# Separate PSUM banks for the last expert's down projection, and its scatter-add split into two column halves

A Trainium2 kernel in raw Bass, reviewed for correctness before it was run.

## The reference

~~~python
import math
import jax, jax.numpy as jnp
from jax import lax
import numpy as np
D_MODEL = 2048
BATCH = 1
SEQ = 128
DEPTH = 1
DEC_BATCH = 1
DEC_SEQ = 512
PAST_LEN = 128
GRID_W = 64
N_HEADS = 12
HEAD_DIM = 128
D_ATTN = N_HEADS * HEAD_DIM
D_SSM = 512
SSM_GROUP = 16
N_GROUPS = D_SSM // SSM_GROUP
STATE_DIM = 64
D_MIX = D_ATTN + D_SSM
D_IN = 3 * D_ATTN + D_SSM
WIN_H = 8
WIN_W = 16
Q_COL_BLOCK = 16
K_COL_BLOCK = 32
N_COL_BLOCKS = GRID_W // Q_COL_BLOCK
CTX_Q_BLOCK = 128
N_EXPERTS = 16
EXPERT_FF = 1024
CAPACITY_FACTOR = 2
EPS = 1e-6
NEG_INF = -1e30
kernel_name = "hymba_natten_s5_ec_diffusion_step"
def rmsnorm(x, g):
    xf = x.astype(jnp.float32)
    y = xf * lax.rsqrt(jnp.mean(xf * xf, axis=-1, keepdims=True) + EPS)
    return (y * g.astype(jnp.float32)).astype(x.dtype)
def adaln(cond, w_ada, b_ada):
    m = jax.nn.silu(cond) @ w_ada + b_ada
    return jnp.split(m[:, None, :], 6, axis=-1)
def modulate(x, shift, scale):
    return x * (1 + scale) + shift
def mixer_inputs(h, p):
    B, L, _ = h.shape
    z = h @ p['w_in']
    q = rmsnorm(z[..., :D_ATTN].reshape(B, L, N_HEADS, HEAD_DIM), p['q_norm'])
    k = rmsnorm(z[..., D_ATTN:2 * D_ATTN].reshape(B, L, N_HEADS, HEAD_DIM), p['k_norm'])
    v = z[..., 2 * D_ATTN:3 * D_ATTN].reshape(B, L, N_HEADS, HEAD_DIM)
    u = z[..., 3 * D_ATTN:]
    return q, k, v, u
def context_attention(q, k, v):
    B, L, H, dh = q.shape
    nb = L // CTX_Q_BLOCK
    qb = jnp.moveaxis(q.reshape(B, nb, CTX_Q_BLOCK, H, dh), 1, 0)
    scale = HEAD_DIM ** -0.5
    def block(qi):
        s = jnp.einsum('bqhd,bkhd->bhqk', qi, k).astype(jnp.float32) * scale
        pr = jax.nn.softmax(s, axis=-1).astype(v.dtype)
        return jnp.einsum('bhqk,bkhd->bqhd', pr, v)
    o = lax.map(block, qb)
    return jnp.moveaxis(o, 0, 1).reshape(B, L, H * dh)
def _col_tables():
    j = np.arange(N_COL_BLOCKS)
    k_start = np.clip(j * Q_COL_BLOCK - WIN_W // 2, 0, GRID_W - K_COL_BLOCK)
    key_cols = k_start[:, None] + np.arange(K_COL_BLOCK)[None, :]
    q_cols = j[:, None] * Q_COL_BLOCK + np.arange(Q_COL_BLOCK)[None, :]
    cs = np.clip(q_cols - WIN_W // 2, 0, GRID_W - WIN_W)
    kc = key_cols[:, None, :]
    mask = (kc >= cs[..., None]) & (kc < cs[..., None] + WIN_W)
    dc_idx = np.clip(kc - q_cols[..., None], -(WIN_W - 1), WIN_W - 1) + (WIN_W - 1)
    return key_cols, mask, dc_idx
def neighbourhood_attention(q, k, v, k_ctx, v_ctx, rpb):
    B, L, H, dh = q.shape
    rows = L // GRID_W
    kh = min(WIN_H, rows)
    key_cols, col_mask, dc_idx = _col_tables()
    qg = q.reshape(B, rows, N_COL_BLOCKS, Q_COL_BLOCK, H, dh)
    kg = k.reshape(B, rows, GRID_W, H, dh)
    vg = v.reshape(B, rows, GRID_W, H, dh)
    rpb_cols = rpb[:, :, dc_idx]
    mask = jnp.asarray(col_mask)[:, :, None, :]
    scale = HEAD_DIM ** -0.5
    n_loc = kh * K_COL_BLOCK
    def row_block(r):
        rs = jnp.clip(r - kh // 2, 0, rows - kh)
        kr = lax.dynamic_slice_in_dim(kg, rs, kh, axis=1)[:, :, key_cols]
        vr = lax.dynamic_slice_in_dim(vg, rs, kh, axis=1)[:, :, key_cols]
        qr = lax.dynamic_index_in_dim(qg, r, axis=1, keepdims=False)
        s_loc = jnp.einsum('bjqhd,bijkhd->bhjqik', qr, kr).astype(jnp.float32) * scale
        dr_idx = rs + jnp.arange(kh) - r + (WIN_H - 1)
        bias = jnp.transpose(rpb_cols[:, dr_idx], (0, 2, 3, 1, 4))
        s_loc = jnp.where(mask, s_loc + bias.astype(jnp.float32), NEG_INF)
        s_loc = s_loc.reshape(B, H, N_COL_BLOCKS, Q_COL_BLOCK, n_loc)
        s_ctx = jnp.einsum('bjqhd,bkhd->bhjqk', qr, k_ctx).astype(jnp.float32) * scale
        pr = jax.nn.softmax(jnp.concatenate([s_loc, s_ctx], axis=-1), axis=-1).astype(v.dtype)
        p_loc = pr[..., :n_loc].reshape(B, H, N_COL_BLOCKS, Q_COL_BLOCK, kh, K_COL_BLOCK)
        o = (jnp.einsum('bhjqik,bijkhd->bjqhd', p_loc, vr)
             + jnp.einsum('bhjqk,bkhd->bjqhd', pr[..., n_loc:], v_ctx))
        return o.reshape(B, GRID_W, H * dh)
    o = lax.map(row_block, jnp.arange(rows))
    return jnp.moveaxis(o, 0, 1).reshape(B, L, H * dh)
def ssm_discretize(p):
    a = lax.complex(p['ssm_a_re'].astype(jnp.float32), p['ssm_a_im'].astype(jnp.float32))
    dt = jnp.exp(p['ssm_log_dt'].astype(jnp.float32))[..., None]
    a_bar = jnp.exp(a * dt)
    b = lax.complex(p['ssm_b_re'].astype(jnp.float32), p['ssm_b_im'].astype(jnp.float32))
    b_bar = ((a_bar - 1) / a)[..., None] * b
    return a_bar, b_bar
def _ssm_combine(e1, e2):
    a1, b1 = e1
    a2, b2 = e2
    return a1 * a2, a2 * b1 + b2
def ssm_scan(uc, a_bar, b_bar, reverse):
    bu = jnp.einsum('blgc,gpc->blgp', uc, b_bar)
    a = jnp.broadcast_to(a_bar[None, None], (1, uc.shape[1]) + a_bar.shape)
    return lax.associative_scan(_ssm_combine, (a, bu), axis=1, reverse=reverse)
def s5_states(u, p, h0):
    B, L, _ = u.shape
    a_bar, b_bar = ssm_discretize(p)
    uc = u.astype(jnp.float32).reshape(B, L, N_GROUPS, SSM_GROUP).astype(jnp.complex64)
    hs = []
    for direction in range(2):
        a_cum, h = ssm_scan(uc, a_bar[direction], b_bar[direction], reverse=(direction == 1))
        if h0 is not None:
            h = h + a_cum * h0[:, direction][:, None]
        hs.append(h)
    return hs
def s5_readout(hs, u, p):
    B, L, _ = u.shape
    c = lax.complex(p['ssm_c_re'].astype(jnp.float32), p['ssm_c_im'].astype(jnp.float32))
    uf = u.astype(jnp.float32)
    y = p['ssm_d'].astype(jnp.float32) * uf
    for direction in range(2):
        y = y + jnp.einsum('blgp,gcp->blgc', hs[direction], c[direction]).real.reshape(B, L, D_SSM)
    g = jax.nn.gelu(y)
    out = g * jax.nn.sigmoid(g @ p['w_glu'].astype(jnp.float32) + p['b_glu'].astype(jnp.float32))
    return out.astype(u.dtype)
def expert_choice_ffn(x, p):
    B, L, D = x.shape
    cap = CAPACITY_FACTOR * L // N_EXPERTS
    aff = jax.nn.softmax((x @ p['w_router']).astype(jnp.float32), axis=-1)
    g, idx = lax.top_k(jnp.swapaxes(aff, 1, 2), cap)
    bidx = jnp.arange(B)[:, None, None]
    xs = x[bidx, idx]
    h = (jax.nn.silu(jnp.einsum('becd,edf->becf', xs, p['w_gate']))
         * jnp.einsum('becd,edf->becf', xs, p['w_up']))
    y = jnp.einsum('becf,efd->becd', h, p['w_down']) * g[..., None].astype(x.dtype)
    return jnp.zeros_like(x).at[bidx, idx].add(y)
def context_layer(x, mod, p):
    sh1, sc1, g1, sh2, sc2, g2 = mod
    h = modulate(rmsnorm(x, p['norm1']), sh1, sc1)
    q, k, v, u = mixer_inputs(h, p)
    attn = context_attention(q, k, v)
    hs = s5_states(u, p, None)
    finals = jnp.stack([hs[0][:, -1], hs[1][:, 0]], axis=1)
    ssm = s5_readout(hs, u, p)
    x = x + g1 * (jnp.concatenate([attn, ssm], axis=-1) @ p['w_out'])
    h = modulate(rmsnorm(x, p['norm2']), sh2, sc2)
    x = x + g2 * expert_choice_ffn(h, p)
    return x, k, v, finals
def latent_layer(x, mod, k_ctx, v_ctx, h0, p):
    sh1, sc1, g1, sh2, sc2, g2 = mod
    h = modulate(rmsnorm(x, p['norm1']), sh1, sc1)
    q, k, v, u = mixer_inputs(h, p)
    attn = neighbourhood_attention(q, k, v, k_ctx, v_ctx, p['rpb'])
    ssm = s5_readout(s5_states(u, p, h0), u, p)
    x = x + g1 * (jnp.concatenate([attn, ssm], axis=-1) @ p['w_out'])
    h = modulate(rmsnorm(x, p['norm2']), sh2, sc2)
    x = x + g2 * expert_choice_ffn(h, p)
    return x
def setup_inputs(seed: int = 0) -> dict:
    key = jax.random.key(seed)
    ks = jax.random.split(key, 32)
    f32 = jnp.float32
    def nrm(k, shape, s):
        return jax.random.normal(k, shape, f32) * s
    G, P = N_GROUPS, STATE_DIM
    n = jnp.arange(P, dtype=f32)
    return {
        "x_prompt": nrm(ks[0], (BATCH, SEQ, D_MODEL), 1.0),
        "x_sample": nrm(ks[1], (DEC_BATCH, DEC_SEQ, D_MODEL), 1.0),
        "cache_k": nrm(ks[2], (DEC_BATCH, DEPTH, PAST_LEN, N_HEADS, HEAD_DIM), 1.0),
        "cache_v": nrm(ks[3], (DEC_BATCH, DEPTH, PAST_LEN, N_HEADS, HEAD_DIM), 1.0),
        "state_ssm_re": nrm(ks[4], (DEC_BATCH, DEPTH, 2, G, P), 0.5),
        "state_ssm_im": nrm(ks[5], (DEC_BATCH, DEPTH, 2, G, P), 0.5),
        "c": nrm(ks[6], (DEC_BATCH, D_MODEL), 1.0),
        "c_ctx": nrm(ks[7], (D_MODEL,), 1.0),
        "w_ada": nrm(ks[8], (DEPTH, D_MODEL, 6 * D_MODEL), 0.5 * D_MODEL ** -0.5),
        "b_ada": nrm(ks[9], (DEPTH, 6 * D_MODEL), 0.02),
        "norm1_g": 1.0 + nrm(ks[10], (DEPTH, D_MODEL), 0.02),
        "norm2_g": 1.0 + nrm(ks[11], (DEPTH, D_MODEL), 0.02),
        "w_in": nrm(ks[12], (DEPTH, D_MODEL, D_IN), D_MODEL ** -0.5),
        "q_norm_g": 1.0 + nrm(ks[13], (DEPTH, HEAD_DIM), 0.02),
        "k_norm_g": 1.0 + nrm(ks[14], (DEPTH, HEAD_DIM), 0.02),
        "rel_pos_bias": nrm(ks[15], (DEPTH, N_HEADS, 2 * WIN_H - 1, 2 * WIN_W - 1), 0.5),
        "ssm_a_re": -0.5 + nrm(ks[16], (DEPTH, 2, G, P), 0.01),
        "ssm_a_im": math.pi * n + nrm(ks[17], (DEPTH, 2, G, P), 0.01),
        "ssm_log_dt": jax.random.uniform(ks[18], (DEPTH, 2, G), f32, math.log(0.001), math.log(0.1)),
        "ssm_b_re": nrm(ks[19], (DEPTH, 2, G, P, SSM_GROUP), SSM_GROUP ** -0.5),
        "ssm_b_im": nrm(ks[20], (DEPTH, 2, G, P, SSM_GROUP), SSM_GROUP ** -0.5),
        "ssm_c_re": nrm(ks[21], (DEPTH, 2, G, SSM_GROUP, P), P ** -0.5),
        "ssm_c_im": nrm(ks[22], (DEPTH, 2, G, SSM_GROUP, P), P ** -0.5),
        "ssm_d": nrm(ks[23], (DEPTH, D_SSM), 0.5),
        "w_glu": nrm(ks[24], (DEPTH, D_SSM, D_SSM), D_SSM ** -0.5),
        "b_glu": nrm(ks[25], (DEPTH, D_SSM), 0.02),
        "w_out": nrm(ks[26], (DEPTH, D_MIX, D_MODEL), D_MIX ** -0.5),
        "w_router": nrm(ks[27], (DEPTH, D_MODEL, N_EXPERTS), D_MODEL ** -0.5),
        "w_expert_gate": nrm(ks[28], (DEPTH, N_EXPERTS, D_MODEL, EXPERT_FF), D_MODEL ** -0.5),
        "w_expert_up": nrm(ks[29], (DEPTH, N_EXPERTS, D_MODEL, EXPERT_FF), D_MODEL ** -0.5),
        "w_expert_down": nrm(ks[30], (DEPTH, N_EXPERTS, EXPERT_FF, D_MODEL), EXPERT_FF ** -0.5),
    }
def reference(x_prompt, x_sample, cache_k, cache_v, state_ssm_re, state_ssm_im, c, c_ctx,
              w_ada, b_ada, norm1_g, norm2_g, w_in, q_norm_g, k_norm_g, rel_pos_bias,
              ssm_a_re, ssm_a_im, ssm_log_dt, ssm_b_re, ssm_b_im, ssm_c_re, ssm_c_im,
              ssm_d, w_glu, b_glu, w_out, w_router, w_expert_gate, w_expert_up, w_expert_down):
    xp = x_prompt
    xs = x_sample
    ks_out, vs_out, hre_out, him_out = [], [], [], []
    for l in range(DEPTH):
        p = dict(norm1=norm1_g[l], norm2=norm2_g[l], w_in=w_in[l], q_norm=q_norm_g[l],
                 k_norm=k_norm_g[l], rpb=rel_pos_bias[l], ssm_a_re=ssm_a_re[l],
                 ssm_a_im=ssm_a_im[l], ssm_log_dt=ssm_log_dt[l], ssm_b_re=ssm_b_re[l],
                 ssm_b_im=ssm_b_im[l], ssm_c_re=ssm_c_re[l], ssm_c_im=ssm_c_im[l],
                 ssm_d=ssm_d[l], w_glu=w_glu[l], b_glu=b_glu[l], w_out=w_out[l],
                 w_router=w_router[l], w_gate=w_expert_gate[l], w_up=w_expert_up[l],
                 w_down=w_expert_down[l])
        mod_ctx = adaln(c_ctx[None, :], w_ada[l], b_ada[l])
        mod_lat = adaln(c, w_ada[l], b_ada[l])
        xp, k_l, v_l, h_l = context_layer(xp, mod_ctx, p)
        ks_out.append(k_l)
        vs_out.append(v_l)
        hre_out.append(jnp.real(h_l))
        him_out.append(jnp.imag(h_l))
        h0 = lax.complex(state_ssm_re[:, l].astype(jnp.float32), state_ssm_im[:, l].astype(jnp.float32))
        xs = latent_layer(xs, mod_lat, cache_k[:, l], cache_v[:, l], h0, p)
    new_cache_k = jnp.stack(ks_out, axis=1)
    new_cache_v = jnp.stack(vs_out, axis=1)
    new_state_re = jnp.stack(hre_out, axis=1)
    new_state_im = jnp.stack(him_out, axis=1)
    return (xp, xs, new_cache_k, new_cache_v, new_state_re, new_state_im)
_drawn_inputs = setup_inputs
def setup_inputs(seed=0):
    import zlib
    import numpy as np
    out = dict(_drawn_inputs(seed))
    spreads = {}
    factors = {'cache_k': 3.801,
     'cache_v': 3.13,
     'state_ssm_re': 3.573,
     'state_ssm_im': 3.532,
     'norm1_g': 2.946,
     'norm2_g': 7.852,
     'q_norm_g': 8.0,
     'k_norm_g': 2.847,
     'rel_pos_bias': 5.431,
     'ssm_a_re': 19.059,
     'ssm_c_re': 3.299,
     'ssm_c_im': 3.23,
     'w_glu': 6.728,
     'b_glu': 52.402}
    for name, (base, spread) in spreads.items():
        noise = np.random.default_rng([zlib.crc32(name.encode()), seed]).standard_normal(out[name].shape)
        drawn = base * np.exp(spread * noise) if base else spread * noise
        out[name] = __import__('jax').numpy.asarray(drawn.astype(out[name].dtype))
    for name, factor in factors.items():
        out[name] = (out[name] * factor).astype(out[name].dtype)
    return out
~~~

## The kernel before

This version passed the check below.

Parts that the change does not touch are left out, as marked.

~~~python
from contextlib import ExitStack, contextmanager
import math
import numpy as np
import concourse.bass as bass
from concourse import mybir
F32 = mybir.dt.float32
U32 = mybir.dt.uint32
ALU = mybir.AluOpType
ACT = mybir.ActivationFunctionType
AX = mybir.AxisListType.X
P = 128
D = 2048
KT = D // P
N_CTX = 128
N_LAT = 512
TOK = N_CTX + N_LAT
TT = TOK // P
GRID_W = 64
ROWS = N_LAT // GRID_W
HEADS = 12
HD = 128
D_ATTN = HEADS * HD
D_SSM = 512
STATE = 64
SSM_C = 16
MIX_T = (D_ATTN + D_SSM) // P
EXPERTS = 16
FF = 1024
CAP_L = 2 * N_LAT // EXPERTS
CAP_C = 2 * N_CTX // EXPERTS
SLOTS = CAP_L + CAP_C
EPS = 1e-6
NEG = -1e30
RPB_W = 31
RPB_H = 15
SPAN = 7 * RPB_W + 32 + 16
RPB_PAD = 16
BANK = 512
ADA_RING = 4
ADA_PIECES = 16
KEY_START = [0, 64, 192, 256]
VARIANT = [0, 1, 1, 2]
SSM_FIRST, SSM_EACH = 4, 6
BIAS_OFF = [16, 8, 0]
START = 12
RING_SLOTS = 8
NEAR = 4
class Chain:
    def __init__(self, eng, sem):
        self.eng, self.sem, self.base, self.k = eng, sem, 0, 0
    def mark(self, ins):
        ins.then_inc(self.sem, 1)
        self.k += 1
    def wait(self):
        self.eng.wait_ge(self.sem, self.base + self.k)
    def link(self, ins):
        self.mark(ins)
        self.wait()
    @contextmanager
    def body(self, i, per):
# ... lines 61 to 66 left out
def trunk_step(nc, t, out):
    ctx = ExitStack()
    with ctx:
        def sb(name, shape, dt=F32):
            return ctx.enter_context(nc.sbuf_tensor(name, shape, dt))
        free = []
        def sem(name):
            return ctx.enter_context(nc.semaphore(name))
        def free_sem(name, start=START):
            s = sem(name)
            free.append((s, start))
            return s
        def apart(eng):
            eng.sem_inc(s_steps, 1)
        mod_d = nc.dram_tensor("mod_rows", (2, 6 * D), F32, kind="Internal").ap()
        u_d = nc.dram_tensor("u_rows", (TOK, D_SSM), F32, kind="Internal").ap()
        k_d = nc.dram_tensor("k_lags", (4, SSM_C, 8, 240), F32, kind="Internal").ap()
        h2_d = nc.dram_tensor("h2_rows", (TOK, D), F32, kind="Internal").ap()
        PS = ctx.enter_context(nc.psum_tensor("PS", [P, 8 * BANK], F32))
        def bank(b, n=BANK, at=0):
            return PS[:, b * BANK + at:b * BANK + at + n]
        consts = sb("consts", [P, 352])
# ... lines 89 to 119 left out
        X_ = take(64 * SSM_C + 16)
        X = X_[:, 0:1024].rearrange("p (g c) -> p g c", c=SSM_C)
# ... lines 122 to 134 left out
        Q = take(22 * P, 64).rearrange("p (n h s) -> p n h s", n=22, h=2)
# ... lines 136 to 144 left out
        BT = take(2048).rearrange("p (e n) -> p e n", e=16)
        W = take(16 * 144).rearrange("p (d i j c) -> p d i j c", d=2, i=8, j=9)
        cs = take(2560).rearrange("p (x e n) -> p x e n", x=2, e=16)
        magT = take(1280).rearrange("p (e n) -> p e n", e=16)
        T = take(1024).rearrange("p (i n) -> p i n", i=8)
# ... lines 150 to 158 left out
        NW = 5
# ... lines 160 to 208 left out
        at(7 * 4096)
        gate1.append(take(1024).rearrange("p (c n) -> p c n", c=2))
        gated = [take(512) for _ in range(2)]
        w_r = take(256).rearrange("p (k e) -> p k e", k=KT)
        aff = take(TT * 16).rearrange("p (t e) -> p t e", t=TT)
        stat = take(40).rearrange("p (t n) -> p t n", t=TT)
        h2 = [work[:, i * D:(i + 1) * D] for i in range(2)]
        def h2T(tt, b):
            first = 4 * b if b < 3 else HEADS + 1
            return mixT_[:, first * TOK:(first + 4) * TOK].rearrange("p (k t) -> p k t", k=4)[:, :, tt * P:(tt + 1) * P]
        junk = mixT_[:, HEADS * TOK:HEADS * TOK + BANK]
        ssq = take(TT * 4).rearrange("p (t n) -> p t n", t=TT)
        slot_gate = take(16, SLOTS)
        slot_row = take(16, SLOTS).bitcast(U32)
        row_from = [take(1, CAP_L).bitcast(U32) for _ in range(2)]
        ctx_row = take(16, CAP_C).bitcast(U32)
        ctx_from = [take(1, CAP_C).bitcast(U32) for _ in range(2)]
        row_to = [take(1, SLOTS).bitcast(U32) for _ in range(2)]
        RING = RING_SLOTS
        w_ring = [work[:, i * 4096:(i + 1) * 4096] for i in (1, 6, 2, 3, 4, 5)] + [hT_[:, 6144:6144 + 4096], work[:, 0:4096]]
        gate2 = mixT_[0:SLOTS, 0:D]
        xs = [mixT_[:, D * (1 + i):D * (2 + i)] for i in range(2)]
        y_e = [mixT_[0:SLOTS, D * (3 + i):D * (4 + i)] for i in range(2)]
        xsT = [hT_[:, i * 1280:(i + 1) * 1280].rearrange("p (k s) -> p k s", k=KT) for i in range(2)]
        act_g = hT_[:, 2560:2560 + 8 * SLOTS]
        actT = [hT_[:, 3200 + i * 640:3840 + i * 640].rearrange("p (k s) -> p k s", k=8) for i in range(2)]
        s_xsum = sem("s_xsum")
        s_ssum = sem("s_ssum")
        s_nroot = sem("s_nroot")
        s_steps = sem("s_steps")
        s_const = sem("s_const")
        s_small = sem("s_small")
        s_bload = sem("s_bload")
        s_xa = sem("s_xa")
        s_xb = sem("s_xb")
        s_xn = sem("s_xn")
        s_xt = sem("s_xt")
# ... lines 246 to 358 left out
        s_sg = sem("s_sg")
        s_hh = free_sem("s_hh")
        s_ye = free_sem("s_ye")
        s_scat = sem("s_scat")
        s_added = free_sem("s_added")
        s_xss = sem("s_xss")
        s_fin = sem("s_fin")
        s_dve = sem("s_dve")
        s_pool = sem("s_pool")
        y_out, new_k, new_v, st_re, st_im = (out[n] for n in ("y", "new_k", "new_v", "st_re", "st_im"))
        w_in_v = t["w_in"].rearrange("(k p) n -> p k n", p=P)
        w_ada_v = t["w_ada"].rearrange("(k p) n -> p k n", p=P)
        w_out_v = t["w_out"].rearrange("(k p) n -> p k n", p=P)
        w_gate_v = t["w_gate"].rearrange("e (b p i) n -> p e b i n", p=P, i=NEAR)
        w_up_v = t["w_up"].rearrange("e (b p i) n -> p e b i n", p=P, i=NEAR)
        w_down_v = t["w_down"].rearrange("e (b p i) n -> p e b (i n)", p=P, i=2)
        ORDER = [0, 1, 8, 2, 3, 9, 4, 5, 10, 6, 7, 11]
        USED = [0, 1, 3, 2, 4, 6, 5, 7, 9, 8, 10, 11]
        def used_up_to(r):
            return r + 1 if r < 8 else r - (r - 8) % 12 + USED[(r - 8) % 12] + 1
        def done_gate_up(e):
            return 8 if isinstance(e, int) and e == 0 else 12 * e + 7
        def windows(a):
            if a == 4:
                return [(64, TT - 1, 0, P)]
            first = KEY_START[a]
            if first % P == 0:
                local = [(64, first // P, 0, P), (64 + P, first // P + 1, 0, P)]
            else:
                return [(0, first // P, 64, P), (P, first // P + 1, 0, P), (64 + 256, None, 0, P),
                        (2 * P, first // P + 2, 0, 64)]
            return local + [(64 + 256, None, 0, P)]
        block = ctx.enter_context(nc.Block())
        @block.sync
        def _(sp):
            for s, n in free:
                sp.sem_inc(s, n)
# ... lines 396 to 456 left out
            def late(n):
# ... lines 458 to 460 left out
                cols = slice(2 * D + p * BANK, 2 * D + (p + 1) * BANK)
                sp.dma_start(late_ring[x], w_ada_v[:, 8 * x:8 * x + 8, cols]).then_inc(s_late[x], 16)
                if x == 0:
                    if p >= 2:
                        sp.wait_ge(s_late_row, p - 1)
                    sp.dma_start(b_late[p % 2], t["b_ada"][:, cols].to_broadcast([2, BANK])).then_inc(s_late[0], 16)
            def head_cache(h):
                s = h % 2
# ... lines 469 to 503 left out
            sp.wait_ge(s_late_mm, 32)
            sp.dma_start(w_out_ring[0], w_out_v[:, :, 0:BANK]).then_inc(s_wout[0], 16)
            sp.wait_ge(s_kmm, HEADS)
            sp.dma_start(x1, t["x"].rearrange("(t p) d -> p t d", p=P)).then_inc(s_xre, 16)
            for s in range(2):
                sp.wait_ge(s_late_out[s], 16 * 8)
            for n in range(4):
                s = n % 2
                if n >= 2:
                    sp.wait_ge(s_omm, START + 5 * (n - 1))
                if n == 1:
                    sp.wait_ge(s_pv, 5 * HEADS)
# ... lines 516 to 518 left out
                if n >= 1:
                    sp.dma_start(w_out_ring[s], w_out_v[:, :, n * BANK:(n + 1) * BANK]).then_inc(s_wout[s], 16)
                if n >= 2:
                    sp.wait_ge(s_x1, START + 5 * (n - 1))
                for c in range(2):
                    sp.dma_start(gate1[s][:, c, :], mod_d[1 - c:2 - c, 2 * D + n * BANK:2 * D + (n + 1) * BANK]
                                 .to_broadcast([P, BANK])).then_inc(s_g1[s], 16)
            for dst, part in ((scale2, 4), (shift2, 3)):
                for c in range(2):
# ... lines 528 to 532 left out
            def piece(e, j, r):
# ... lines 534 to 541 left out
                sp.dma_start(dst, src).then_inc(s_w[r % RING], 16)
            sp.wait_ge(s_omm, START + 15)
            piece(0, 0, 0)
            sp.wait_ge(s_x1, START + 15)
            sp.wait_ge(s_n2rows, 2)
            piece(0, 1, 1)
            sp.wait_ge(s_omm, START + 20)
            piece(0, 2, 2)
            piece(0, 3, 3)
# ... lines 551 to 556 left out
                sp.wait_ge(s_h2out[s], 16 * (3 - s))
            sp.wait_ge(s_h2T, 4 * TT)
            piece(0, 7, 7)
            def next_piece(e, j, r, before):
                sp.wait_ge(s_used, START + before + used_up_to(r - RING))
                apart(sp)
                piece(e, j, r)
            for q, j in enumerate(ORDER):
                next_piece(1 if j < 8 else 0, j, 8 + q, 0)
            with sp.Fori(0, EXPERTS // 2 - 1) as i:
                for s in range(2):
                    for q, j in enumerate(ORDER):
                        next_piece(2 * i + 2 + s - j // 8, j, 20 + 12 * s + q, 24 * i)
            last = 24 * (EXPERTS // 2 - 1)
            for j in range(8, 12):
                next_piece(EXPERTS - 1, j, 12 + j, last)
            sp.wait_ge(s_vout, 16 * HEADS // 2)
            sp.wait_ge(s_finout, 32)
            sp.wait_ge(s_scat, 16 * EXPERTS)
        @block.scalar
        def _(act):
            act.dma_start(crow, t["c_rows"]).then_inc(s_small, 16)
            for name, r, n in (("b_glu", 0, 4), ("ssm_d", 4, 4), ("norm1", 8, 16), ("q_norm", 24, 1), ("k_norm", 25, 1)):
                act.dma_start(prow[r:r + n, :], t[name]).then_inc(s_small, 16)
            act.dma_start(prow[26:58, :], t["b_ada"][0, 0:2 * D].rearrange("(r n) -> r n", n=P)).then_inc(s_small, 16)
            act.dma_start(ldt, t["log_dt"].rearrange("r (h o) -> (r h) o", o=1)).then_inc(s_rows, 16)
            for dst, name in ((r_are, "a_re"), (r_aim, "a_im"), (Q[:, 21, 0], "h0_re"), (Q[:, 21, 1], "h0_im")):
                act.dma_start(dst, t[name].rearrange("r (h s) -> (r h) s", h=2)).then_inc(s_rows, 16)
            act.wait_ge(s_pt, 1)
            act.wait_ge(s_pcol, 1)
            turned = bank(7, 32, 64)
            act.activation(cT[:, :], turned, ACT.Silu)
            act.wait_ge(s_pcol, 2)
            act.activation(cT_wide[:, :, 0:2], turned.rearrange("p (c k) -> p k c", c=2), ACT.Silu).then_inc(s_ct, 1)
            act.wait_ge(s_pcol, 3)
            for part, s_, tiles in ((0, s_xa, (0, 1)), (1, s_xb, (2, 3, 4))):
                act.wait_ge(s_, 16)
# ... lines 594 to 654 left out
            def chunks_in(m):
# ... lines 656 to 660 left out
                for r in range(ROWS):
                    act.dma_start(uc[8 * r:8 * r + 8], rows[r]).then_inc(s_uc, 16)
                act.dma_start(uc[64:80], u_d[N_LAT:TOK, m * P:(m + 1) * P].rearrange("(j s) n -> j s n", s=8)).then_inc(s_uc, 16)
            def chunks_turned(m):
# ... lines 665 to 729 left out
            for g in range(6 * TT):
                m, at_ = (g - SSM_FIRST) // SSM_EACH, (g - SSM_FIRST) % SSM_EACH
                if g == 3:
                    for half, dst in enumerate((Y, Ys)):
                        act.wait_ge(s_rawT, half + 3)
                        act.activation(dst, bank(4 + 2 * half, 1024).rearrange("p (c g) -> p g c", c=SSM_C), ACT.Copy)\
                            .then_inc(s_cev, 1)
# ... lines 737 to 804 left out
            def late_out(p):
                act.wait_ge(s_late_row, p + 1)
                cols = slice(2 * D + p * BANK, 2 * D + (p + 1) * BANK)
                act.dma_start(mod_d[:, cols], row_late[p % 2]).then_inc(s_late_out[p % 2], 16)
            def step(h):
                g = h - 1
# ... lines 811 to 836 left out
            def square(n, tt):
                act.wait_ge(s_x1, START + 5 * n + tt + 1)
                act.wait_ge(s_ss2, START + 5 * n + tt)
                act.activation(junk, x1[:, tt, n * BANK:(n + 1) * BANK], ACT.Square, accum_out=ssq[:, tt, n:n + 1])\
                    .then_inc(s_ss2, 1)
# ... lines 842 to 844 left out
            for tt in range(TT):
                square(3, tt)
                act.wait_ge(s_ssum, tt + 1)
                act.activation(stat[:, tt, 5:6], stat[:, tt, 0:1], ACT.Sqrt, bias=eps[:, :], scale=1 / D).then_inc(s_nroot, 1)
                act.dma_start(y_out[tt * P:(tt + 1) * P, :], x1[:, tt, :]).then_inc(s_x1out, 16)
                act.wait_ge(s_h2, NEAR * (tt + 1))
                act.dma_start(h2_d[tt * P:(tt + 1) * P, :], h2[tt % 2]).then_inc(s_h2out[tt % 2], 16)
# ... lines 852 to 859 left out
            act.wait_ge(s_logit, TT)
            act.dma_start(gate2[0:CAP_L, :], mod_d[1:2, 5 * D:6 * D].to_broadcast([CAP_L, D])).then_inc(s_gate2, 16)
            act.dma_start(gate2[CAP_L:SLOTS, :], mod_d[0:1, 5 * D:6 * D].to_broadcast([CAP_C, D])).then_inc(s_gate2, 16)
            def tokens_out(e, s):
                for b in range(4):
                    act.wait_ge(s_xsT, 4 * e + b + 1)
                    rows = bank(7).rearrange("p (k r) -> p k r", k=4)
                    act.activation(xsT[s][:, 4 * b:4 * b + 4, 0:CAP_L], rows[:, :, 0:P:2], ACT.Copy)
                    act.activation(xsT[s][:, 4 * b:4 * b + 4, CAP_L:SLOTS], rows[:, :, 1:P:8], ACT.Copy).then_inc(s_xsev, 1)
            def hidden(e):
                act.wait_ge(s_used, START + done_gate_up(e))
                act.wait_ge(s_hh, START + 2 * e)
                act.activation(act_g[:, 0:6 * SLOTS], bank(0, 6 * SLOTS), ACT.Silu).then_inc(s_sg, 1)
                act.activation(act_g[:, 6 * SLOTS:8 * SLOTS], bank(1, 2 * SLOTS), ACT.Silu).then_inc(s_sg, 1)
            act.wait_ge(s_x1out, 16 * TT)
            tokens_out(0, 0)
# ... lines 876 to 883 left out
        def _(pe):
# ... lines 885 to 912 left out
            def columns(g, part):
# ... lines 914 to 925 left out
                last.then_inc(s_cols, 1)
            def powers_turned(b, first, n, mods):
                if b == 0:
                    pe.wait_ge(s_qrows, 1)
# ... lines 930 to 957 left out
            for g in range(4):
# ... lines 959 to 976 left out
                u_block(4 * g + 3, range(3, TT))
            def turn_b(half):
                for c in range(SSM_C):
                    last = turn(bank(4 + 2 * half, 64, 64 * c), Brows[:, half:half + 2, :, c].rearrange("p h s -> p (h s)"), 64)
                last.then_inc(s_rawT, 1)
            def turn_c(half):
                for c in range(SSM_C):
                    last = turn(bank(4 + 2 * half, 64, 64 * c), Crows[:, c, half:half + 2, :].rearrange("p h s -> p (h s)"), 64)
# ... lines 985 to 1285 left out
            for n in range(1, 4):
                pe.wait_ge(s_wout[n % 2], 16 * (n // 2 + 1))
                for tt in range(TT):
                    pe.wait_ge(s_x1, START + 5 * n + tt - 4)
                    out_tile(n, tt, range(MIX_T)).then_inc(s_omm, 1)
                    if n == 3 and tt == 0:
# ... lines 1292 to 1299 left out
            pe.wait_ge(s_aff, TT)
            turn(bank(1, P)[0:EXPERTS, :], aff[:, 4, :]).then_inc(s_affT, 1)
            pe.wait_ge(s_top, 1)
            turn(bank(2, 16)[0:SLOTS, :], top_v, 16)
            turn(bank(2, 16, 16)[0:SLOTS, :], top_f, 16).then_inc(s_topT, 1)
            def turn_four(e, s, b):
                pe.wait_ge(s_xsev, 4 * e + b)
# ... lines 1307 to 1313 left out
            def gate_up(s, j, r, rounds):
# ... lines 1315 to 1317 left out
                for k in range(4 * (j // 2), 4 * (j // 2) + 4):
                    for f in range(8):
                        opens = k == 0 and (f == 0 or (f == 6 and u == 0))
                        for h in range(2):
                            last = pe.matmul(hidden_at(u, f)[64 * h:64 * h + 64, :],
                                             w[:, k % 4, f // 2, f % 2, 64 * h:64 * h + 64], xsT[s][:, k, :],
                                             start=opens, stop=(k == KT - 1), skip_group_check=True)
                last.then_inc(s_used, 1)
            def down(e, s, k, r, rounds):
                if k % 2 == 0:
                    landed(r, rounds)
                w = w_ring[r % RING].rearrange("p (k n) -> p k n", k=2)
                for c in range(3):
                    if k == 0:
                        pe.wait_ge(s_ye, START + 6 * (e - 1) + 2 * c + 2)
                    for g, first, n, col in ((0, 0, 32, c), (1, 32, 32, c), (2, 64, 16, c), (3, 32 * c, 32 if c < 2 else 16, 3)):
                        last = pe.matmul(bank(3 + c)[32 * g:32 * g + n, :], actT[s][:, k, first:first + n],
                                         w[:, k % 2, col * BANK:(col + 1) * BANK], start=(k == 0), stop=(k == 7))
                if k % 2 == 1:
                    last.then_inc(s_used, 1)
            def expert(e, s, r0, rounds, tokens):
                pe.wait_ge(s_xsev, 4 * e + 4)
                pe.wait_ge(s_hh, START + 2 * e)
                for j in range(9):
                    if j < 8:
                        gate_up(s, j, r0 + ORDER.index(j), rounds)
                    if j:
                        down(e - 1, 1 - s, j - 1, r0 + ORDER.index(8 + (j - 1) // 2), rounds)
                    if tokens is not None and j % 2 == 1:
                        if j == 1:
                            pe.wait_ge(s_gath[1 - s], tokens)
                        turn_four(e + 1, 1 - s, j // 2)
            pe.wait_ge(s_gath[0], 32)
            for b in range(4):
                turn_four(0, 0, b)
            pe.wait_ge(s_xsev, 4)
            for j in range(8):
                gate_up(0, j, j, 0)
                if j % 2 == 1:
                    if j == 1:
                        pe.wait_ge(s_gath[1], 32)
                    turn_four(1, 1, j // 2)
            for e in range(1, EXPERTS):
                expert(e, e % 2, 12 * e - 4, 0, 32 * ((e + 1) // 2 + 1) if e + 1 < EXPERTS else None)
            def last_down(k, c):
                w = w_ring[(12 * EXPERTS - 4 + k // 2) % RING].rearrange("p (k n) -> p k n", k=2)
                for g, first, n, col in ((0, 0, 32, c), (1, 32, 32, c), (2, 64, 16, c), (3, 32 * c, 32 if c < 2 else 16, 3)):
                    last = pe.matmul(bank(3 + c)[32 * g:32 * g + n, :], actT[1][:, k, first:first + n],
                                     w[:, k % 2, col * BANK:(col + 1) * BANK], start=(k == 0), stop=(k == 7))
                return last
            pe.wait_ge(s_hh, START + 2 * EXPERTS)
            for k in range(6):
                if k % 2 == 0:
                    landed(12 * EXPERTS - 4 + k // 2, 0)
                for c in range(3):
                    if k == 0:
                        pe.wait_ge(s_ye, START + 6 * (EXPERTS - 2) + 2 * c + 2)
                    last_down(k, c)
            landed(12 * EXPERTS - 1, 0)
            for c in range(3):
                last_down(6, c)
                last_down(7, c).then_inc(s_used, 1)
        @block.vector
        def _(dve):
            ch = Chain(dve, s_dve)
            TT_, TS_, STT = dve.tensor_tensor, dve.tensor_scalar, dve.scalar_tensor_tensor
            dve.wait_ge(s_pt, 1)
            dve.tensor_copy(pcol[:, :], bank(7, 58)).then_inc(s_pcol, 1)
            dve.memset(cT_wide, 0.0).then_inc(s_pcol, 1)
            dve.wait_ge(s_pcol, 1)
            ch.link(TS_(q_gain[:, :], q_gain_raw, HD ** -0.5, None, ALU.mult))
            dve.memset(eps[:, :], EPS).then_inc(s_pcol, 1)
            ch.link(TS_(b_scale_c, b_scale_c, 1.0, None, ALU.add))
            dve.wait_ge(s_const, 16)
            ch.link(dve.tensor_reduce(eye16, ident.rearrange("p (i c) -> p c i", c=SSM_C), AX, ALU.add))
# ... lines 1393 to 1395 left out
            def discretised():
# ... lines 1397 to 1400 left out
                ch.mark(TS_(r[3], r_aim, dt, None, ALU.mult))
                TS_(r[1], r_are, dt, None, ALU.mult).then_inc(s_rdve, 1)
                ch.wait()
                MAGIC = 1.5 * 2.0 ** 23
                C1 = 6.28125
# ... lines 1406 to 1413 left out
                ch.link(STT(r[5], r[4], -1.0, r[4], ALU.mult, ALU.max))
                TS_(r[5], r[5], -1.0, math.pi / 2, ALU.mult, ALU.add).then_inc(s_rdve, 1)
                dve.wait_ge(s_ract, 5)
                dve.wait_ge(s_rdve, 2)
# ... lines 1418 to 1433 left out
                ch.link(TT_(r[9], r[11], r[12], ALU.mult))
                TS_(Q[:, 17, 0], r[9], -1.0, None, ALU.mult).then_inc(s_rdve, 1)
            def x_norm(i):
                dve.wait_ge(s_xss, 1 if i < 2 else 2)
                ch.link(dve.reciprocal(small[:, 32 + i:33 + i], small[:, 24 + i:25 + i]))
                TS_(x_rows[i], x_rows[i], small[:, 32 + i:33 + i], None, ALU.mult).then_inc(s_xn, 1)
            def x_turned(i):
                for b in range(4):
# ... lines 1442 to 1452 left out
            for g in range(4):
                if g == 1:
                    discretised()
                for part in range(2):
# ... lines 1457 to 1469 left out
                    else:
                        TT_(dst, cols, bias, ALU.add).then_inc(s_mods, 1)
                dve.wait_ge(s_mods, 2 * g + 2)
                dve.wait_ge(s_xevd, 12)
# ... lines 1474 to 1479 left out
            def input_rows():
# ... lines 1481 to 1489 left out
                TT_(scr[1], raw[0], f[1], ALU.mult).then_inc(s_bbar, 2)
                ch.wait()
                dve.wait_ge(s_bbar, 2)
                ch.mark(TT_(x_flat, x_flat, scr[0], ALU.add))
                ch.mark(TT_(Xs, Xs, scr[1], ALU.subtract))
                ch.link(TT_(mh0, mag8, H0, ALU.mult))
            def input_matrices(m):
# ... lines 1497 to 1500 left out
                for d in range(2):
                    g = slice(32 * d + 8 * m, 32 * d + 8 * m + 8)
                    dst, tmp = [A[:, 1024 * d:1024 * d + 1024].rearrange("p (i s c) -> p i s c", i=8, s=8) for A in (A2, A1)]
                    for to, tab, src in ((dst, D9, X), (tmp, I9, Xs)):
                        power = tab[:, g, d:d + 8][:, :, ::-1].unsqueeze(3).to_broadcast([P, 8, 8, SSM_C])
                        ch.mark(TT_(to, src[:, g, :].unsqueeze(2).to_broadcast([P, 8, 8, SSM_C]), power, ALU.mult))
                ch.wait()
                TT_(A2[:, 0:2048], A2[:, 0:2048], A1[:, 0:2048], ALU.add).then_inc(s_Bp, 1)
            def reversed_u(m):
# ... lines 1510 to 1512 left out
            def states(m):
# ... lines 1514 to 1529 left out
                last.then_inc(s_z, 1)
                ch.wait()
                dve.wait_ge(s_z, m + 1)
                ch.link(TT_(z1, z1, z2, ALU.add))
# ... lines 1534 to 1541 left out
                H = Hb.rearrange("p (d i) n -> p d i n", d=2)
# ... lines 1543 to 1590 left out
            def normed(h, which):
                dst, gain, done = ((qT, q_gain[:, :], s_qn), (kT, k_gain, s_kn))[which]
                dve.wait_ge(s_root, 2 * h + which + 1)
                ch.link(dve.reciprocal(rstd, rstd))
                STT(dst[h % 2], bank(2 * which, TOK), gain, rstd, ALU.mult, ALU.mult).then_inc(done, 1)
            def late_row(p):
                dve.wait_ge(s_late_mm, 2 * p + 2)
# ... lines 1598 to 1622 left out
            def gain(n, tt):
                dve.wait_ge(s_omm, START + 5 * n + tt + 1)
                dve.wait_ge(s_x1, START + 5 * n + tt - 1)
                buf = gated[(5 * n + tt) % 2]
                ch.link(TT_(buf, bank(tt), gate1[n % 2][:, 0 if tt < 4 else 1, :], ALU.mult))
                xs_ = x1[:, tt, n * BANK:(n + 1) * BANK]
                TT_(xs_, xs_, buf, ALU.add).then_inc(s_x1, 1)
            def norm(tt):
                c = 0 if tt < 4 else 1
                dve.wait_ge(s_ss2, START + 15 + tt + 1)
                dve.tensor_reduce(stat[:, tt, 0:1], ssq[:, tt, :], AX, ALU.add).then_inc(s_ssum, 1)
                dve.wait_ge(s_nroot, tt + 1)
# ... lines 1635 to 1640 left out
                for i in range(NEAR):
                    ch.mark(STT(rows[:, i], natural[0][:, i], stat[:, tt, 1:2], natural[1][:, i], ALU.mult, ALU.mult))
                ch.wait()
                for i in range(NEAR):
                    TT_(rows[:, i], rows[:, i], natural[2][:, i], ALU.add).then_inc(s_h2, 1)
            def route(tt):
                dve.wait_ge(s_logit, tt + 1)
                dve.tensor_reduce(stat[:, tt, 2:3], bank(7, 16, 16 * tt), AX, ALU.max, negate=True).then_inc(s_nmx, 1)
                dve.wait_ge(s_eaff, tt + 1)
                ch.link(dve.reciprocal(stat[:, tt, 4:5], stat[:, tt, 3:4]))
                TS_(aff[:, tt, :], aff[:, tt, :], stat[:, tt, 4:5], None, ALU.mult).then_inc(s_aff, 1)
            def best(vals, eight):
                ch.link(dve.max(top_v[:, eight], vals))
# ... lines 1654 to 1671 left out
                    route(TT - 1)
                best(affT[:, 0:N_LAT], slice(8 * k, 8 * k + 8))
            dve.wait_ge(s_affT, 2)
            ch.link(dve.tensor_copy(affT[:, N_LAT:TOK], bank(1, P)[0:EXPERTS, :]))
            for k in range(CAP_C // 8):
                best(affT[:, N_LAT:TOK], slice(CAP_L + 8 * k, CAP_L + 8 * k + 8))
            lo, hi = top_a[:, 0:CAP_L], top_a[:, SLOTS:SLOTS + CAP_L]
            ch.mark(TS_(lo, top_i[:, 0:CAP_L], GRID_W - 1, 3, ALU.bitwise_and, ALU.logical_shift_left))
            ch.mark(TS_(hi, top_i[:, 0:CAP_L], 6, None, ALU.logical_shift_right))
            ch.link(dve.tensor_copy(top_f[:, CAP_L:SLOTS], top_i[:, CAP_L:SLOTS]))
            ch.mark(TS_(top_f[:, CAP_L:SLOTS], top_f[:, CAP_L:SLOTS], float(N_LAT), None, ALU.add))
            ch.link(TT_(lo, lo, hi, ALU.bitwise_or))
            dve.tensor_copy(top_f[:, 0:CAP_L], lo).then_inc(s_top, 1)
            dve.wait_ge(s_topT, 1)
            ch.mark(dve.tensor_copy(slot_gate, bank(2, 16)[0:SLOTS, :]))
            ch.link(dve.tensor_copy(ctx_row, bank(2, 16, 16)[CAP_L:SLOTS, :]))
            dve.tensor_copy(slot_row, bank(2, 16, 16)[0:SLOTS, :]).then_inc(s_slot, 1)
            ch.wait()
            dve.wait_ge(s_gate2, 32)
            def hidden(e, s):
                dve.wait_ge(s_used, START + done_gate_up(e))
                dst = actT[s].rearrange("p k s -> p (k s)")
                dve.wait_ge(s_sg, 2 * e + 1)
                TT_(dst[:, 0:6 * SLOTS], bank(2, 6 * SLOTS), act_g[:, 0:6 * SLOTS], ALU.mult).then_inc(s_hh, 1)
                dve.wait_ge(s_sg, 2 * e + 2)
                TT_(dst[:, 6 * SLOTS:8 * SLOTS], bank(1, 2 * SLOTS, 2 * SLOTS), act_g[:, 6 * SLOTS:8 * SLOTS], ALU.mult)\
                    .then_inc(s_hh, 1)
            def result(e, s):
                dve.wait_ge(s_added, START + e)
                last = isinstance(e, int) and e == EXPERTS - 1
                if not last:
                    dve.wait_ge(s_used, START + 12 * e + 20)
                for j in range(3):
                    if last:
                        dve.wait_ge(s_used, START + 12 * e + 9 + j)
                    cols = slice(j * BANK, (j + 1) * BANK)
                    STT(y_e[s][:, cols], bank(3 + j)[0:SLOTS, :], slot_gate[:, bass.ds(e, 1)], gate2[:, cols],
                        ALU.mult, ALU.mult).then_inc(s_ye, 1)
                    rows, cols = slice(32 * j, min(32 * j + 32, SLOTS)), slice(3 * BANK, 4 * BANK)
                    n = rows.stop - rows.start
                    STT(y_e[s][rows, cols], bank(3 + j)[96:96 + n, :], slot_gate[rows, bass.ds(e, 1)], gate2[rows, cols],
                        ALU.mult, ALU.mult).then_inc(s_ye, 1)
            hidden(0, 0)
            with dve.Fori(0, EXPERTS // 2 - 1) as i:
                for s in range(2):
                    hidden(2 * i + 1 + s, 1 - s)
                    result(2 * i + s, s)
            hidden(EXPERTS - 1, 1)
            result(EXPERTS - 2, 0)
            result(EXPERTS - 1, 1)
        @block.gpsimd
        def _(pool):
            ch = Chain(pool, s_pool)
            TT_ = pool.tensor_tensor
            def complex_product(re, im, a, b, scratch):
                t0, t1 = scratch
                ch.mark(TT_(t0, a[0], b[0], ALU.mult))
                ch.link(TT_(t1, a[1], b[1], ALU.mult))
                ch.link(TT_(re, t0, t1, ALU.subtract))
                ch.mark(TT_(t0, a[0], b[1], ALU.mult))
                ch.link(TT_(t1, a[1], b[0], ALU.mult))
                ch.link(TT_(im, t0, t1, ALU.add))
            pool.wait_ge(s_rdve, 3)
            pool.wait_ge(s_ract, 5)
            c0, s0, t0, t1 = r_tmp[0], r_tmp[1], r_tmp[2], r_tmp[3]
            src = (r_tmp[7], r_tmp[6])
            for n, (re, im) in enumerate(((c0, s0), (r_tmp[4], r_tmp[5]), (Q[:, 18, 0], Q[:, 19, 0]))):
                complex_product(re, im, src, src, (t0, t1))
# ... lines 1740 to 1757 left out
            def phases(m):
# ... lines 1759 to 1763 left out
                ch.mark(pool.tensor_copy(magT.rearrange("p (d i) n -> p d i n", d=2),
                                         groups(mag8, m).unsqueeze(3).to_broadcast([P, 2, 8, 80])))
                ch.wait()
                ch.mark(pool.memset(magT[:, :, 0], 0.0))
                ch.mark(pool.memset(magT[:, :, 64], 0.0))
# ... lines 1769 to 1798 left out
            pool.wait_ge(s_bload, 96)
            pool.tensor_scalar(Crows[:, :, 1], Crows[:, :, 1], -1.0, None, ALU.mult).then_inc(s_cneg, 1)
            pool.wait_ge(s_tab, 10)
            ch.link(pool.memset(X_[:, 1024:1040], 0.0))
# ... lines 1803 to 1821 left out
            for c in range(2):
                ch.link(TT_(scale2[:, c, :], scale2[:, c, :], norm2, ALU.mult))
                TT_(scale2[:, c, :], scale2[:, c, :], norm2, ALU.add).then_inc(s_n2rows, 1)
            def rows_of(e, rows=slot_row):
                return rows[:, e:e + 1] if isinstance(e, int) else rows[:, bass.ds(e, 1)]
            def gather(e, s):
# ... lines 1828 to 1831 left out
                pool.tensor_copy(ctx_from[s], rows_of(e, ctx_row)).then_inc(s_row, 1)
                pool.wait_ge(s_row, 2 * e + 2)
                apart(pool)
                for at_, rows in ((row_from[s], slice(0, P, 2)), (ctx_from[s], slice(1, P, 8))):
                    pool.indirect_dma_start(xs[s][rows], None, h2_d,
                                            bass.IndirectOffsetOnAxis(ap=at_, axis=0)).then_inc(s_gath[s], 16)
            def scatter(e, s):
                if not isinstance(e, int) or e > 0:
                    pool.wait_ge(s_scat, 16 * e)
                    apart(pool)
                pool.sem_inc(s_added, 1)
                pool.tensor_copy(row_to[s], rows_of(e)).then_inc(s_row_to, 1)
                pool.wait_ge(s_row_to, e + 1)
                apart(pool)
                pool.wait_ge(s_ye, START + 6 * e + 6)
                apart(pool)
                pool.indirect_dma_start(y_out, bass.IndirectOffsetOnAxis(ap=row_to[s], axis=0), y_e[s], None,
                                        compute_op=ALU.add).then_inc(s_scat, 16)
            pool.wait_ge(s_logit, TT)
            for s in range(2):
                ch.link(pool.memset(xs[s], 0.0))
            pool.wait_ge(s_slot, 1)
            for s in range(2):
                pool.wait_ge(s_h2out[s], 16 * (3 - s))
            gather(0, 0)
            gather(1, 1)
            pool.wait_ge(s_x1out, 16 * TT)
            gather(2, 0)
            with pool.Fori(0, EXPERTS // 2 - 2) as i:
                for s in range(2):
                    gather(2 * i + 3 + s, 1 - s)
                    scatter(2 * i + s, s)
            gather(EXPERTS - 1, 1)
            for e in range(EXPERTS - 4, EXPERTS):
                scatter(e, e % 2)
            pool.wait_ge(s_scat, 16 * EXPERTS)
def kernel(**inputs):
    import numpy as _np
    import concourse.bacc as _bacc
    from concourse import mybir as _mybir
    from concourse.bass_utils import run_bass_kernel_spmd as _run
    a = {k: _np.asarray(v) for k, v in inputs.items()}
    lat = a["x_sample"][0].reshape(ROWS, GRID_W, D).transpose(1, 0, 2).reshape(N_LAT, D)
    q, k = _np.arange(16)[:, None], _np.arange(32)[None, :]
    first = [_np.maximum(q - 8, 0), q, _np.minimum(q + 8, 16)]
    mask = _np.stack([_np.where((k >= f) & (k < f + 16), 0.0, NEG) for f in first], 1)
    mask = _np.repeat(mask.reshape(16, 96), 8, axis=0)
    consts = _np.concatenate([_np.eye(P), _np.ones((P, P)), mask], axis=1).astype(_np.float32)
    arrays = {
        "x": _np.concatenate([lat, a["x_prompt"][0]], axis=0),
        "c_rows": _np.stack([a["c_ctx"], a["c"][0]]).reshape(32, P),
        "cache_k": a["cache_k"].reshape(P, D_ATTN), "cache_v": a["cache_v"].reshape(P, D_ATTN),
        "h0_re": a["state_ssm_re"].reshape(32, P), "h0_im": a["state_ssm_im"].reshape(32, P),
        "w_ada": a["w_ada"][0], "b_ada": a["b_ada"], "norm1": a["norm1_g"].reshape(16, P), "norm2": a["norm2_g"],
# ... lines 1886 to 1898 left out
    t = {n: nc.dram_tensor(f"in_{n}", v.shape, _mybir.dt.from_np(v.dtype), kind="ExternalInput").ap()
         for n, v in arrays.items()}
    shapes = {"y": (TOK, D), "new_k": (P, D_ATTN), "new_v": (P, D_ATTN), "st_re": (32, P), "st_im": (32, P)}
    out = {n: nc.dram_tensor(f"out_{n}", s, F32, kind="ExternalOutput").ap() for n, s in shapes.items()}
# ... lines 1903 to 1910 left out
~~~

## The change

The change shortens the tail of the expert loop. The last expert's down projection accumulates in banks 6, 7 and 0, so the PE no longer waits for VectorE to empty banks 3 to 5 of the expert before it. Its result is scattered in two halves of 1024 columns, the first starting once its columns are ready. Row indices for the halves, twice the token row plus the half, are computed once by VectorE in the routing tail.

~~~diff
--- before.py
+++ after.py
@@ -223,8 +223,9 @@
         row_from = [take(1, CAP_L).bitcast(U32) for _ in range(2)]
         ctx_row = take(16, CAP_C).bitcast(U32)
         ctx_from = [take(1, CAP_C).bitcast(U32) for _ in range(2)]
         row_to = [take(1, SLOTS).bitcast(U32) for _ in range(2)]
+        half_row = [take(1, SLOTS).bitcast(U32) for _ in range(2)]
         RING = RING_SLOTS
         w_ring = [work[:, i * 4096:(i + 1) * 4096] for i in (1, 6, 2, 3, 4, 5)] + [hT_[:, 6144:6144 + 4096], work[:, 0:4096]]
         gate2 = mixT_[0:SLOTS, 0:D]
         xs = [mixT_[:, D * (1 + i):D * (2 + i)] for i in range(2)]
@@ -373,8 +374,10 @@
         w_up_v = t["w_up"].rearrange("e (b p i) n -> p e b i n", p=P, i=NEAR)
         w_down_v = t["w_down"].rearrange("e (b p i) n -> p e b (i n)", p=P, i=2)
         ORDER = [0, 1, 8, 2, 3, 9, 4, 5, 10, 6, 7, 11]
         USED = [0, 1, 3, 2, 4, 6, 5, 7, 9, 8, 10, 11]
+        def last_bank(c):
+            return bank((6, 7, 0)[c])
         def used_up_to(r):
             return r + 1 if r < 8 else r - (r - 8) % 12 + USED[(r - 8) % 12] + 1
         def done_gate_up(e):
             return 8 if isinstance(e, int) and e == 0 else 12 * e + 7
@@ -571,9 +574,9 @@
             for j in range(8, 12):
                 next_piece(EXPERTS - 1, j, 12 + j, last)
             sp.wait_ge(s_vout, 16 * HEADS // 2)
             sp.wait_ge(s_finout, 32)
-            sp.wait_ge(s_scat, 16 * EXPERTS)
+            sp.wait_ge(s_scat, 16 * EXPERTS + 16)
         @block.scalar
         def _(act):
             act.dma_start(crow, t["c_rows"]).then_inc(s_small, 16)
             for name, r, n in (("b_glu", 0, 4), ("ssm_d", 4, 4), ("norm1", 8, 16), ("q_norm", 24, 1), ("k_norm", 25, 1)):
@@ -1359,20 +1362,19 @@
                     turn_four(1, 1, j // 2)
             for e in range(1, EXPERTS):
                 expert(e, e % 2, 12 * e - 4, 0, 32 * ((e + 1) // 2 + 1) if e + 1 < EXPERTS else None)
             def last_down(k, c):
+                dst = last_bank(c)
                 w = w_ring[(12 * EXPERTS - 4 + k // 2) % RING].rearrange("p (k n) -> p k n", k=2)
                 for g, first, n, col in ((0, 0, 32, c), (1, 32, 32, c), (2, 64, 16, c), (3, 32 * c, 32 if c < 2 else 16, 3)):
-                    last = pe.matmul(bank(3 + c)[32 * g:32 * g + n, :], actT[1][:, k, first:first + n],
+                    last = pe.matmul(dst[32 * g:32 * g + n, :], actT[1][:, k, first:first + n],
                                      w[:, k % 2, col * BANK:(col + 1) * BANK], start=(k == 0), stop=(k == 7))
                 return last
             pe.wait_ge(s_hh, START + 2 * EXPERTS)
             for k in range(6):
                 if k % 2 == 0:
                     landed(12 * EXPERTS - 4 + k // 2, 0)
                 for c in range(3):
-                    if k == 0:
-                        pe.wait_ge(s_ye, START + 6 * (EXPERTS - 2) + 2 * c + 2)
                     last_down(k, c)
             landed(12 * EXPERTS - 1, 0)
             for c in range(3):
                 last_down(6, c)
@@ -1686,8 +1688,11 @@
             ch.mark(dve.tensor_copy(slot_gate, bank(2, 16)[0:SLOTS, :]))
             ch.link(dve.tensor_copy(ctx_row, bank(2, 16, 16)[CAP_L:SLOTS, :]))
             dve.tensor_copy(slot_row, bank(2, 16, 16)[0:SLOTS, :]).then_inc(s_slot, 1)
             ch.wait()
+            for half in range(2):
+                ch.mark(TS_(half_row[half], slot_row[:, EXPERTS - 1:EXPERTS], 1, half, ALU.logical_shift_left, ALU.bitwise_or))
+            ch.wait()
             dve.wait_ge(s_gate2, 32)
             def hidden(e, s):
                 dve.wait_ge(s_used, START + done_gate_up(e))
                 dst = actT[s].rearrange("p k s -> p (k s)")
@@ -1695,16 +1700,23 @@
                 TT_(dst[:, 0:6 * SLOTS], bank(2, 6 * SLOTS), act_g[:, 0:6 * SLOTS], ALU.mult).then_inc(s_hh, 1)
                 dve.wait_ge(s_sg, 2 * e + 2)
                 TT_(dst[:, 6 * SLOTS:8 * SLOTS], bank(1, 2 * SLOTS, 2 * SLOTS), act_g[:, 6 * SLOTS:8 * SLOTS], ALU.mult)\
                     .then_inc(s_hh, 1)
+            def last_result(e, s):
+                dve.wait_ge(s_added, START + e)
+                for j in range(3):
+                    dve.wait_ge(s_used, START + 12 * e + 9 + j)
+                    cols = slice(j * BANK, (j + 1) * BANK)
+                    STT(y_e[s][:, cols], last_bank(j)[0:SLOTS, :], slot_gate[:, e:e + 1], gate2[:, cols],
+                        ALU.mult, ALU.mult).then_inc(s_ye, 1)
+                    rows, cols = slice(32 * j, min(32 * j + 32, SLOTS)), slice(3 * BANK, 4 * BANK)
+                    n = rows.stop - rows.start
+                    STT(y_e[s][rows, cols], last_bank(j)[96:96 + n, :], slot_gate[rows, e:e + 1], gate2[rows, cols],
+                        ALU.mult, ALU.mult).then_inc(s_ye, 1)
             def result(e, s):
                 dve.wait_ge(s_added, START + e)
-                last = isinstance(e, int) and e == EXPERTS - 1
-                if not last:
-                    dve.wait_ge(s_used, START + 12 * e + 20)
+                dve.wait_ge(s_used, START + 12 * e + 20)
                 for j in range(3):
-                    if last:
-                        dve.wait_ge(s_used, START + 12 * e + 9 + j)
                     cols = slice(j * BANK, (j + 1) * BANK)
                     STT(y_e[s][:, cols], bank(3 + j)[0:SLOTS, :], slot_gate[:, bass.ds(e, 1)], gate2[:, cols],
                         ALU.mult, ALU.mult).then_inc(s_ye, 1)
                     rows, cols = slice(32 * j, min(32 * j + 32, SLOTS)), slice(3 * BANK, 4 * BANK)
@@ -1717,9 +1729,9 @@
                     hidden(2 * i + 1 + s, 1 - s)
                     result(2 * i + s, s)
             hidden(EXPERTS - 1, 1)
             result(EXPERTS - 2, 0)
-            result(EXPERTS - 1, 1)
+            last_result(EXPERTS - 1, 1)
         @block.gpsimd
         def _(pool):
             ch = Chain(pool, s_pool)
             TT_ = pool.tensor_tensor
@@ -1846,8 +1858,19 @@
                 pool.wait_ge(s_ye, START + 6 * e + 6)
                 apart(pool)
                 pool.indirect_dma_start(y_out, bass.IndirectOffsetOnAxis(ap=row_to[s], axis=0), y_e[s], None,
                                         compute_op=ALU.add).then_inc(s_scat, 16)
+            def last_scatter(e, s):
+                pool.wait_ge(s_scat, 16 * e)
+                apart(pool)
+                pool.sem_inc(s_added, 1)
+                for half, done in enumerate((3, 6)):
+                    pool.wait_ge(s_ye, START + 6 * e + done)
+                    apart(pool)
+                    pool.indirect_dma_start(y_out.rearrange("t (h d) -> (t h) d", h=2),
+                                            bass.IndirectOffsetOnAxis(ap=half_row[half], axis=0),
+                                            y_e[s][:, half * D // 2:(half + 1) * D // 2], None,
+                                            compute_op=ALU.add).then_inc(s_scat, 16)
             pool.wait_ge(s_logit, TT)
             for s in range(2):
                 ch.link(pool.memset(xs[s], 0.0))
             pool.wait_ge(s_slot, 1)
@@ -1861,11 +1884,12 @@
                 for s in range(2):
                     gather(2 * i + 3 + s, 1 - s)
                     scatter(2 * i + s, s)
             gather(EXPERTS - 1, 1)
-            for e in range(EXPERTS - 4, EXPERTS):
+            for e in range(EXPERTS - 4, EXPERTS - 1):
                 scatter(e, e % 2)
-            pool.wait_ge(s_scat, 16 * EXPERTS)
+            last_scatter(EXPERTS - 1, 1)
+            pool.wait_ge(s_scat, 16 * EXPERTS + 16)
 def kernel(**inputs):
     import numpy as _np
     import concourse.bacc as _bacc
     from concourse import mybir as _mybir
~~~

## The check

The check is the build for the chip, then a run in the instruction-level simulator with its race detector on. The run must end, and the outputs must be finite and agree with the reference within bounds. The ways it can end:

A. it passes
B. a data race: two accesses to the same memory (SBUF, PSUM or DRAM) that nothing orders, a PSUM bank conflict among them
C. a semaphore race: a wait that different increments can meet, or an increment or clear that is not ordered with a wait and can change what the wait sees
D. deadlock or hang: instructions wait on each other for ever, whether the build finds the cycle, the simulator stops, or the run times out
E. NaN or inf turns up in an output or on the way
F. wrong values: finite, but they differ from the reference by more than the check allows
G. a read of memory that was never written or still holds another tile's data, or an access out of bounds
H. the build refuses the kernel: no space, an operand or instruction that the hardware rules do not allow, or a check of the builder such as low-precision accumulation
I. the chip stops the program with an error

## The review, before the run

**Row indices on VectorE (least trusted).** `slot_row` is written by `dve.tensor_copy(slot_row, bank(2, 16, 16)[0:SLOTS, :]).then_inc(s_slot, 1)`. The new loop then reads it on the same engine: `TS_(half_row[half], slot_row[:, EXPERTS - 1:EXPERTS], 1, half, ...)`. Only `ch.wait()` stands between them.

`Chain.wait` waits for `self.base + self.k` on `s_dve`, and `k` grows only in `mark`. The last marked instruction before this point is the `ctx_row` copy, whose `ch.link` has already waited. The `slot_row` copy raises only `s_slot`, so this `ch.wait()` is already met and says nothing about that copy. No `dve.wait_ge(s_slot, 1)` exists here.

The read takes column 15 of 16, the last one the copy writes. The Trainium skill's VectorE page says program order and the DRAIN do not make a same-engine read-after-write safe; a semaphore is needed.

The rest of the kernel follows that rule. After `TT_(scr[1], ...).then_inc(s_bbar, 2)` it has `ch.wait()` and also `dve.wait_ge(s_bbar, 2)`. After `last.then_inc(s_z, 1)` it has `dve.wait_ge(s_z, m + 1)`. `gain` waits on VectorE's own `s_x1` before reusing `gated`, and `square` waits on its own `s_ss2` before rewriting `junk`. A detector that needs those waits reports this pair. In the old code the `ch.wait()` was harmless, because VectorE did not read `slot_row` there.

**Two scatters in flight.** `last_scatter` issues half 1 without waiting for half 0. The `(t h) d` view gives rows 2r and 2r+1, at most 1279 of 1280, so the bytes are disjoint. A detector that charges an indirect write with all of `y_out` would report this too. Scatter 14 is complete first: `pool.wait_ge(s_scat, 16 * e)` is 240.

**Scatter counts.** Fifteen scatters give 240 and the halves add 32, so the total is 272. Both final waits use `16 * EXPERTS + 16`, which is 272.

**`s_ye` thresholds.** `last_result` increments in the order columns 0:512, a quarter-block strip, columns 512:1024, strip, columns 1024:1536, strip. After 3 increments columns 0:1024 are ready. After 6 everything is ready. Safe.

**`s_used`.** Expert 0 gives 8, then each expert gives 12, reaching 188 after expert 15's loop. `result(14)` waits for 12·14+20 = 188. The three final increments reach 189, 190 and 191, matching `12 * e + 9 + j`. No deadlock was found.

**PSUM banks.**
- Bank 0 held gate values. `pe.wait_ge(s_hh, START + 2 * EXPERTS)` follows VectorE's `hidden(15)`, which follows ACT's reads through `s_sg`.
- Bank 7 was emptied by `tokens_out(15)`, covered by `s_xsev` at 64 before expert 15.
- Bank 6 has no visible use in the expert loop.
- `result(14)` reads banks 3 to 5 while the PE writes 6, 7 and 0, so the two do not collide. Dropping the `s_ye` wait is sound.
- Each bank's four groups sit in separate quadrants and each opens with `start=(k == 0)`.

**`y_e[1]` reuse.** `s_added >= START + 15` comes after scatter 14 saw `s_scat` at 224, so scatter 13 has finished reading the buffer. Safe.

**`half_row` to Pool.** The second `ch.wait()` does cover both marked shifts, and Pool reaches the DMA through later `s_ye` increments. Safe.

**Dtypes and space.** All operands are U32, with the same two-integer-operation form as the existing `lo` computation. Two more columns are taken from the slab. Its full size is not shown, but the growth is tiny.

If the simulator executes VectorE in order, the values would be correct, so the race report is the expected first failure.

Chances: A 0.10, B 0.83, C 0.01, D 0.01, E 0.01, F 0.01, G 0.01, H 0.02, I 0.00.

Forecast: B.

## The result

The version failed with a data race.

~~~text
RaceCondition: Single-core race (core 0)
READ(work) without proper synchronization with prior op WRITE(work) which is DVE instruction #759, but this READ is only synchronized with DVE instructions through #758.
Prior Instruction I-18421 : DVE TensorCopy wait:S[s_dve]>=404 out=[dt.uint32@work_set+31132:[[31240, 80], [1, 16]]] in=[dt.float32@PS_set+1040:[[4096, 80], [1, 16]]]  update:S[s_slot]++1
Current Instruction I-18423 : DVE TensorScalarPtr wait:S[s_dve]>=404 out=[dt.uint32@work_set+31170:[[31240, 80], [1, 1]]] in=[dt.uint32@work_set+31147:[[31240, 80], [1, 1]], 1, 0] op0=AluOpType.logical_shift_left reverse0=False op1=AluOpType.bitwise_or reverse1=False apply_transpose=False is_tensor_scalar_addr=False is_scalar_tensor_tensor=False is_tensor_tensor_scan=False negate_second_output=False  update:S[s_dve]++1
~~~

## The repair

A later version passed the same check. Against the failing version:

~~~diff
--- before.py
+++ after.py
@@ -1683,18 +1683,19 @@
             ch.link(dve.tensor_copy(top_f[:, CAP_L:SLOTS], top_i[:, CAP_L:SLOTS]))
             ch.mark(TS_(top_f[:, CAP_L:SLOTS], top_f[:, CAP_L:SLOTS], float(N_LAT), None, ALU.add))
             ch.link(TT_(lo, lo, hi, ALU.bitwise_or))
             dve.tensor_copy(top_f[:, 0:CAP_L], lo).then_inc(s_top, 1)
             dve.wait_ge(s_topT, 1)
             ch.mark(dve.tensor_copy(slot_gate, bank(2, 16)[0:SLOTS, :]))
             ch.link(dve.tensor_copy(ctx_row, bank(2, 16, 16)[CAP_L:SLOTS, :]))
             dve.tensor_copy(slot_row, bank(2, 16, 16)[0:SLOTS, :]).then_inc(s_slot, 1)
             ch.wait()
+            dve.wait_ge(s_slot, 1)
             for half in range(2):
                 ch.mark(TS_(half_row[half], slot_row[:, EXPERTS - 1:EXPERTS], 1, half, ALU.logical_shift_left, ALU.bitwise_or))
             ch.wait()
             dve.wait_ge(s_gate2, 32)
             def hidden(e, s):
                 dve.wait_ge(s_used, START + done_gate_up(e))
                 dst = actT[s].rearrange("p k s -> p (k s)")
                 dve.wait_ge(s_sg, 2 * e + 1)
                 TT_(dst[:, 0:6 * SLOTS], bank(2, 6 * SLOTS), act_g[:, 0:6 * SLOTS], ALU.mult).then_inc(s_hh, 1)
~~~

## Why

The fault is in the routing tail of the VectorE program. Four steps follow one another there:

- `ch.link(dve.tensor_copy(ctx_row, bank(2, 16, 16)[CAP_L:SLOTS, :]))` marks the chain and waits for it.
- `dve.tensor_copy(slot_row, bank(2, 16, 16)[0:SLOTS, :]).then_inc(s_slot, 1)` writes `slot_row` and raises only `s_slot`.
- `ch.wait()` waits for `self.base + self.k` on `s_dve`. Nothing is marked on the chain in between, so the target is still the count the `ctx_row` link already waited for.
- The new loop reads `slot_row[:, EXPERTS - 1:EXPERTS]`.

The tool message shows this in numbers. The write, I-18421, carries `wait:S[s_dve]>=404` and `update:S[s_slot]++1`. The read, I-18423, carries the same `wait:S[s_dve]>=404`. No increment of `s_dve` lies between, so the second wait orders nothing after the first. Hence the read is "only synchronized with DVE instructions through #758", while the write is #759.

The addresses name the operands. The write covers 16 columns from `work_set+31132`, and its source `PS_set+1040` is bank 2 (2·512) plus 16. The read is at 31147 = 31132 + 15, the last column written. Counting the `take` calls, `slot_row` takes 16 columns, `row_from` 2, `ctx_row` 16, `ctx_from` 2 and `row_to` 2. That puts `half_row[0]` at 31170, the printed output address. The scalars `1, 0` agree, so this is the trip with `half` = 0. The trip with `half` = 1 reads the same column with no further wait, but the report covers only the first.

The old code had the same `ch.wait()` after the same copy. It passed because the visible consumer of `slot_row` at that point was on Pool, behind `pool.wait_ge(s_slot, 1)`. The change added a second consumer, on the producer's own engine.

The repair is one line, `dve.wait_ge(s_slot, 1)`, before the loop. It waits on the semaphore the copy itself raises, with the threshold Pool already uses, and so covers both trips. It is a cure: the read is now held until the write has signalled completion. The `ch.wait()` above it still does nothing for `slot_row`.

Nothing else differs in the repaired version. The banks of `last_bank`, the dropped `s_ye` wait, the two scatters of `last_scatter` and the count `16 * EXPERTS + 16` have nothing to do with the failure, and they pass unchanged. In particular, the two scatters in flight together drew no report.

The printed result is the race alone, so it does not show whether the failing version's values would have been right.

## On a chip

It could do real harm: the Trainium skill's page on VectorE reports stale same-engine reads measured on trn2 when no semaphore separates two consecutive VectorE operations, including in the tail of a tile just written, and here the read takes the last column of the copy just before it. A stale index could send rows of half 0 of the last expert's result to wrong rows of `y_out`, or outside it. This exact pair of instructions was not run on a chip, and the page says one intervening VectorE operation removes the effect, so the trip with `half` = 1 may be less exposed.

## The review in hindsight

The review was right on both the letter and the place. The deciding step was to ask which semaphore the producer raises: "The `slot_row` copy raises only `s_slot`, so this `ch.wait()` is already met and says nothing about that copy." The tool's two equal waits, `wait:S[s_dve]>=404`, are that statement in numbers.

It also used the kernel's own habit as evidence, pointing at `ch.wait()` followed by `dve.wait_ge(s_bbar, 2)`, where the producer likewise raised another semaphore. The missing twin of that line was visible before any run.

The second race it raised, the two unordered scatters, was left conditional on how the detector treats an indirect write. The repaired version issues them the same way and passes, so that doubt did not come true.

## What to carry to other kernels

When a change adds a reader of an existing buffer, find the semaphore that its last writer raises and check that the reader waits on that one, or on something that comes after that writer's completion. A chain helper's wait says nothing about an instruction issued after the last one marked on its semaphore; one that signals another semaphore there passes under it. Being on the same VectorE queue does not make a read after a write safe: the race detector rejected this pair, and stale reads of this kind have been measured on trn2.
